# A change to a kernel

A Trainium2 kernel in raw Bass. Each change is traced through the code before it is run; then its result is given, and at the end why.

## The inputs

From the reference program:

~~~python
D_MODEL = 1024
BATCH = 1
SEQ = 512
DEPTH = 2
N_HEADS = D_MODEL // 128
HEAD_DIM = 64
ATTN_W = N_HEADS * 2 * HEAD_DIM
CONV_CH = D_MODEL
CONV_K = 31
D_FF = ((8 * D_MODEL // 3 + 255) // 256) * 256
NUM_BUCKETS = 32
MAX_DISTANCE = 128
Q_BLOCK = 128
N_BRANCH = 2
MIX_IN = 3 * ATTN_W + 2 * CONV_CH + N_BRANCH * D_MODEL
N_MOD = 9
EPS = 1e-6
kernel_name = "hybrid_diffattn_conformer_conv_macaron_adaln"
_drawn_inputs = setup_inputs
def setup_inputs(seed: int = 0) -> dict:
    key = jax.random.key(seed)
    ks = jax.random.split(key, 32)
    def nrm(k, shape, scale):
        return jax.random.normal(k, shape, jnp.float32) * scale
    def gain(k, shape):
        return 1.0 + 0.05 * jax.random.normal(k, shape, jnp.float32)
    L, D = DEPTH, D_MODEL
    return {
        "x": nrm(ks[0], (BATCH, SEQ, D), 1.0),
        "c": nrm(ks[1], (BATCH, D), 1.0),
        "ffn1_norm": gain(ks[2], (L, D)),
        "ffn1_w_in": nrm(ks[3], (L, D, 2 * D_FF), D ** -0.5),
        "ffn1_w_out": nrm(ks[4], (L, D_FF, D), D_FF ** -0.5),
        "mix_norm": gain(ks[5], (L, D)),
        "w_mix_in": nrm(ks[6], (L, D, MIX_IN), D ** -0.5),
        "lambda_q1": nrm(ks[7], (L, HEAD_DIM), 0.1),
        "lambda_k1": nrm(ks[8], (L, HEAD_DIM), 0.1),
        "lambda_q2": nrm(ks[9], (L, HEAD_DIM), 0.1),
        "lambda_k2": nrm(ks[10], (L, HEAD_DIM), 0.1),
        "subln_gain": gain(ks[11], (L, 2 * HEAD_DIM)),
        "w_attn_branch": nrm(ks[12], (L, ATTN_W, D), ATTN_W ** -0.5),
        "conv_dw": nrm(ks[13], (L, CONV_K, CONV_CH), CONV_K ** -0.5),
        "conv_dw_bias": nrm(ks[14], (L, CONV_CH), 0.02),
        "conv_ln_gain": gain(ks[15], (L, CONV_CH)),
        "conv_ln_bias": nrm(ks[16], (L, CONV_CH), 0.02),
        "w_conv_branch": nrm(ks[17], (L, CONV_CH, D), CONV_CH ** -0.5),
        "w_mix_out": nrm(ks[18], (L, D, D), D ** -0.5),
        "ffn2_norm": gain(ks[19], (L, D)),
        "ffn2_w_in": nrm(ks[20], (L, D, 2 * D_FF), D ** -0.5),
        "ffn2_w_out": nrm(ks[21], (L, D_FF, D), D_FF ** -0.5),
        "ada_w": nrm(ks[22], (L, D, N_MOD * D), 0.5 * D ** -0.5),
        "ada_b": nrm(ks[23], (L, N_MOD * D), 0.02),
        "rel_bias": nrm(ks[24], (N_HEADS, NUM_BUCKETS), 0.5),
        "final_norm": gain(ks[25], (D,)),
    }
def setup_inputs(seed=0):
    import zlib
    import numpy as np
    out = dict(_drawn_inputs(seed))
    spreads = {}
    factors = {'ffn1_norm': 5.051,
     'mix_norm': 4.316,
     'lambda_q1': 5.259,
     'lambda_k1': 59.56,
     'lambda_q2': 8.0,
     'lambda_k2': 8.0,
     'subln_gain': 6.356,
     'conv_dw_bias': 8.0,
     'conv_ln_gain': 6.245,
     'conv_ln_bias': 28.801,
     'ffn2_norm': 5.474}
    for name, (base, spread) in spreads.items():
        noise = np.random.default_rng([zlib.crc32(name.encode()), seed]).standard_normal(out[name].shape)
        drawn = base * np.exp(spread * noise) if base else spread * noise
        out[name] = __import__('jax').numpy.asarray(drawn.astype(out[name].dtype))
    for name, factor in factors.items():
        out[name] = (out[name] * factor).astype(out[name].dtype)
    return out
~~~

## The kernel

This version passes the check below. Parts that the changes do not touch are left out, as marked.

~~~python
import math
from contextlib import ExitStack
import numpy as np
import concourse.bass as bass
from concourse import mybir
from concourse.bass import ds
F32 = mybir.dt.float32
F32R = mybir.dt.float32r
ACT = mybir.ActivationFunctionType
AX = mybir.AxisListType
ALU = mybir.AluOpType
P = 128
D = 1024
TOK = 512
DEPTH = 2
HEADS = D // 128
HD = 64
CK = 31
# ... lines 19 to 24 left out
KT = D // P
FT = FF // P
QB = TOK // P
# ... lines 28 to 40 left out
    out, at = {}, 0
# ... lines 42 to 81 left out
def build(nc, a, onehot, out):
    ctx = ExitStack()
    names = {}
    def sem(name):
        if name not in names:
            names[name] = ctx.enter_context(nc.semaphore(name))
        return names[name]
    place = [(nc.sbuf_base + 31) // 32 * 32]
    def at(name, shape, dt, offset=None):
        size = int(np.prod(shape[1:])) * 4
        if offset is None:
            offset = place[0]
            place[0] += (size + 31) // 32 * 32
        assert offset + size <= nc.sbuf_usable_end - 64, name
        return nc.alloc_sbuf_tensor_at(name, shape, dt, offset=offset)
    KB = 1024
    X = at("x_res", [P, KT, TOK], F32)
    h0 = place[0]
    HHI = at("h_hi", [P, KT, TOK], F32R)
    HLO = at("h_lo", [P, KT, TOK], F32R)
# ... lines 102 to 109 stand in the diff
    t0 = place[0]
    T = [at(f"scaled{i}", [P, TOK], F32) for i in range(2)]
    JUNK = [at(f"row_junk{i}", [P, D], F32, t0 + i * 4 * KB) for i in range(2)]
    F = [at(f"full{i}", [P, TOK], F32) for i in range(2)]
    raw_at = place[0]
    ada_raw = [at(f"ada_raw{i}", [P, D], F32, None if i < 2 else r0 + 2 * FT * TOK * 4 + (i - 2) * 4 * KB)
               for i in range(4)]
    acc0 = place[0]
    ACC = at("ada_acc", [P, D], F32)
    OT = at("o_t", [P, TOK], F32)
# ... lines 120 to 128 left out
    MODC = at("modulation", [P, DEPTH * NMOD * KT], F32)
    AC = at("norm_scale", [P, 3, KT], F32)
    GC = at("gates", [P, 3, KT], F32)
    row_sq = at("row_squares", [P, QB], F32)
    row_var = at("row_variance", [P, QB], F32)
# ... lines 134 to 139 stand in the diff
    spare = at("spare", [P, 1], F32)
    eps = at("eps", [P, 1], F32)
    root_warm = at("root_warm", [P, 1], F32)
    minus_half = at("minus_half", [P, 1], F32)
    osum = at("o_square_sum", [P, QB], F32)
# ... lines 145 to 154 left out
    SHI = at("s_hi", [P, FT, TOK], F32R, r0)
    SLO = at("s_lo", [P, FT, TOK], F32R, r0 + FT * TOK * 4)
    AOHI = at("ao_hi", [P, KT, TOK], F32R, r0)
    AOLO = at("ao_lo", [P, KT, TOK], F32R, r0 + 16 * KB)
    C = at("conv", [P, KT, TOK], F32, r0 + 32 * KB)
    CHI = at("conv_hi", [P, KT, TOK], F32R, r0 + 32 * KB)
    GA = at("gate_a", [P, KT, TOK], F32, r0 + 48 * KB)
    MHI = at("merged_hi", [P, KT, TOK], F32R, r0 + 48 * KB)
    MLO = at("merged_lo", [P, KT, TOK], F32R, r0)
    ph = r0 + 64 * KB
    QHI = at("q_hi", [P, TOK], F32R, ph)
    KHI = at("k_hi", [P, TOK], F32R, ph + 2 * KB)
    QLO = at("q_lo", [P, TOK], F32R, raw_at)
    KLO = at("k_lo", [P, TOK], F32R, raw_at + 2 * KB)
    VT = at("v_t", [P, TOK], F32, ph + 4 * KB)
    V = at("v", [P, QB, P], F32, ph + 6 * KB)
    WT = at("weights_t", [P, QB, TOK], F32, ph + 8 * KB)
    GB = at("gate_b", [P, KT, TOK], F32, ph)
    CLO = at("conv_lo", [P, KT, TOK], F32R, ph + 16 * KB)
    PR = [[at(f"probs{par}_{m}", [P, (3 + par) * P], F32, ph + 16 * KB + par * 3 * KB + m * (3 + par) * 512)
           for m in range(2)] for par in range(2)]
    z0 = ph + 23 * KB
    Z = at("glu", [P, TOK + 32], F32, z0)
# ... lines 178 to 183 stand in the diff
    second_t = at("second_scaled", [P, TOK], F32, r0 + 74 * KB)
    ADA0 = at("ada_first", [P, KT, 2 * D], F32, r0)
    XS = at("x_rows", [P, QB, D], F32, r0 + 64 * KB)
    s0 = r0 + 80 * KB
    PV = [at(f"param_rows{l}", [P, P], F32, s0 + 512 * l) for l in range(DEPTH)]
# ... lines 189 to 196 left out
    CWR = at("tap_rows", [P, DEPTH, D], F32, h0 + 24 * KB)
# ... lines 198 to 200 left out
    bank = [ctx.enter_context(nc.psum_tensor(f"bank{i}", [P, TOK], F32)) for i in range(8)]
    G = bank[0:2]
    S = bank[2:4]
    TP = bank[4:6]
    O = bank[6]
    AUX = bank[7]
# ... lines 207 to 213 left out
    HHI2, HLO2 = flat(HHI), flat(HLO)
# ... lines 215 to 231 left out
    w_hi = [sem(f"w_hi_done{s}") for s in range(2)]
    w_lo = [sem(f"w_lo_done{s}") for s in range(2)]
    w_used = [sem(f"w_used{s}") for s in range(2)]
    acc_read = [sem(f"acc_read{b}") for b in range(2)]
    @block.sync
    def _(sp):
        def slab(pair, slot, src, n=8):
            sp.wait_ge(w_lo[slot], pair)
# ... lines 240 to 250 left out
        for s in range(2):
            sp.wait_ge(w_lo[s], 1)
# ... lines 253 to 281 left out
    def _(pool):
# ... lines 283 to 286 left out
        pool.memset(busy[:, :].bitcast(F32), 1.0).then_inc(sem("busy_ready"), 1)
# ... lines 288 to 335 left out
    def _(act):
        def w_hi_next(slot):
            act.wait_ge(w_raw[slot], 2 * 16)
            act.activation(whi_next[slot][:, :, :], raw[slot][:, :, :], ACT.Copy).then_inc(w_hi[slot], 1)
        def w_hi_third(slot):
            act.wait_ge(w_raw[slot], 3 * 16)
            act.wait_ge(sem("ada0_step"), KT + 3)
            act.activation(whi_third[slot][:, :, :], raw[slot][:, :, :], ACT.Copy).then_inc(w_hi[slot], 1)
        def w_hi_part(pair, slot, n=8, used=None):
            act.wait_ge(w_raw[slot], (pair + 1) * 16)
            act.wait_ge(w_used[slot], pair if used is None else used)
            act.activation(whi[slot][:, 0:n, :], raw[slot][:, 0:n, :], ACT.Copy).then_inc(w_hi[slot], 1)
        def root(aux, unit, scale=1.0):
# ... lines 349 to 351 left out
            act.activation(RSTD[:, :], AUX[:, :], ACT.Sqrt, bias=eps[:, 0:1], scale=scale).then_inc(sem("aux_read"), 1)
        def unit_split(u, b, first, hi, func, scale, bias):
            act.wait_ge(sem("unit_t"), u + 1)
            act.wait_ge(sem("unit_lo"), u if first else u - 1)
            act.activation(F[b][:, :], T[b][:, :], func, bias=bias, scale=scale).then_inc(sem("unit_f"), 1)
            act.activation(hi, T[b][:, :], func, bias=bias, scale=scale).then_inc(sem("unit_hi"), 1)
        def unit_hi(u, b, hi, bias=0.0):
            act.wait_ge(sem("unit_t"), u + 1)
            act.activation(hi, T[b][:, :], ACT.Identity, bias=bias).then_inc(sem("unit_hi"), 1)
        def norm_units(l, k, pair):
            first = l == 0 and k == 0
            if first:
# ... lines 364 to 366 left out
            for j in range(KT):
                if j < KT - 1:
                    act.wait_ge(sem("plain_read"), (l * 3 + k) * (KT - 1) + j + 1)
                elif first:
                    act.wait_ge(sem("plain_done"), 4)
                unit_hi(l * UNITS + UNIT_NORM[k] + j, j % 2, HHI[:, j, :],
# ... lines 373 to 378 stand in the diff
        def out_gain(j):
            if j >= 2:
                act.wait_ge(sem("yt_ready"), j - 1)
            act.activation(T[j % 2][:, :], X[:, j, :], ACT.Copy, scale=PT2[:, j:j + 1]).then_inc(sem("y_gained"), 1)
        def out_copy(j):
            act.wait_ge(sem("yt_ready"), j + 1)
            act.activation(YO[:, :, j * P:(j + 1) * P], TP[j % 2][:, :].rearrange("p (t c) -> p t c", c=P), ACT.Copy)\
# ... lines 386 to 400 left out
        act.activation(BR[:, 0:TOK], TP[1][:, :], ACT.Copy).then_inc(sem("br_copied"), 1)
        act.activation(BR[:, TOK:TOK + P], TP[0][:, 0:P], ACT.Copy).then_inc(sem("br_copied"), 1)
        act.wait_ge(sem("consts"), 3)
        for t in range(QB):
            act.wait_ge(sem("xp_ready"), 2 * t + 1)
            act.activation(X[:, 0:4, t * P:(t + 1) * P], S[0][:, :].rearrange("p (j t) -> p j t", t=P), ACT.Copy)\
                .then_inc(sem("x_front"), 1)
            if t < 2:
                act.wait_ge(sem("xp_ready"), 2 * t + 2)
                act.activation(X[:, 4:KT, t * P:(t + 1) * P], (S[1], AUX)[t][:, :].rearrange("p (j t) -> p j t", t=P), ACT.Copy)\
# ... lines 411 to 421 left out
        for l in range(DEPTH):
            act.activation(CW2[:, l * HEADS * CK:(l + 1) * HEADS * CK], TP[l][:, 0:HEADS * CK], ACT.Copy)\
                .then_inc(sem("cw_ready"), 1)
        for t in range(QB):
# ... lines 426 to 428 left out
            if t == 1:
                act.wait_ge(sem("rows_squared"), 1)
                w_hi_next(0)
        act.wait_ge(sem("rows_squared"), QB)
        act.activation(row_var[:, :], row_sq[:, :], ACT.Identity, bias=eps[:, 0:1], scale=1.0 / D).then_inc(sem("row_var"), 1)
        w_hi_next(1)
        act.wait_ge(sem("ssum_clear"), 1)
        act.wait_ge(sem("row_rstd"), 1)
        for t in range(QB):
            act.activation(SSUM[:, t * P:(t + 1) * P], ident[:, :], ACT.Copy, scale=row_rstd[:, t:t + 1]).then_inc(sem("row_sums"), 1)
        act.wait_ge(sem("aux_ready"), 1)
        act.activation(RSTD[:, :], AUX[:, :], ACT.Copy, scale=float(D)).then_inc(sem("aux_read"), 1)
# ... lines 441 to 444 left out
            src = bass.AP(src.tensor, src.offset + (P - 1), [[TOK + P - 1, P], [1, TOK]])
            act.dma_start(BT[:, :], src).then_inc(sem("bt_in"), 16)
        for l in range(DEPTH):
            for w in range(2):
                n_in, n_out = f"ffn{w + 1}_in", f"ffn{w + 1}_out"
# ... lines 450 to 455 stand in the diff
                    w_hi_part(3, 1, used=1)
                    act.wait_ge(sem("first_s"), 1)
                    act.activation(SHI[:, 0, :], F[0][:, :], ACT.Copy).then_inc(sem("s_hi"), 1)
                    act.wait_ge(w_used[0], 3)
                    act.wait_ge(sem("first_t"), 1)
# ... lines 461 to 464 left out
                    act.activation(SHI[:, 2, :], F[0][:, :], ACT.Copy).then_inc(sem("s_hi"), 1)
                    act.wait_ge(sem("second_s"), 1)
                    act.activation(SHI[:, 1, :], F[1][:, :], ACT.Copy).then_inc(sem("s_hi"), 1)
                else:
# ... lines 469 to 472 left out
                    act.activation(SHI[:, 0, :], F[0][:, :], ACT.Copy).then_inc(sem("s_hi"), 1)
                def ffn_tile(i, split=True, gate=G[0]):
# ... lines 475 to 482 left out
                    act.activation(tile(SHI2, i), F[0][:, :], ACT.Copy).then_inc(sem("s_hi"), 1)
                if l + w:
                    ffn_tile(1, False, TP[0])
# ... lines 486 to 494 left out
                last = l * 3 + 1 + 2 * w == DEPTH * 3
                def out_pair(i):
                    for m in range(6):
                        if m % 3 == 2:
                            square_x(l * USES + USE0[n_out] + i, m // 3, (l * 3 + 2 * w) * KT, i * 2 + m // 3)
                            if last:
# ... lines 501 to 523 left out
                def weights(i, hh):
                    act.wait_ge(sem("t_ready"), hh * 4 + (QB - i))
                    act.activation(WT[:, 0:i + 1, i * P:(i + 1) * P],
                                   TP[i % 2][:, 0:(i + 1) * P].rearrange("p (j t) -> p j t", t=P),
                                   ACT.Copy).then_inc(sem("wt_ready"), 1)
# ... lines 529 to 540 left out
                def head_hi(hh, hi):
                    act.wait_ge(sem("o_turned"), hh + 1)
                    act.activation(hi, AUX[:, :], ACT.Copy, scale=subg[:, ds(l, 1)]).then_inc(sem("ao_hi"), 1)
                def mix(h, first):
# ... lines 545 to 558 left out
                    if first:
                        act.wait_ge(sem("first_qk"), 2 * l + 2)
                        act.activation(QHI[:, :], F[1][:, :], ACT.Copy).then_inc(sem("qk_hi"), 1)
                        act.activation(KHI[:, :], SQ[:, :], ACT.Copy).then_inc(sem("qk_hi"), 1)
                    else:
                        weights(1, hh - 1)
                        w_hi_part(p + 1, 0)
                        act.activation(QHI[:, :], G[0][:, :], ACT.Copy, scale=-HD ** -0.5).then_inc(sem("qk_hi"), 1)
# ... lines 567 to 569 left out
                        act.activation(KHI[:, :], G[1][:, :], ACT.Copy).then_inc(sem("qk_hi"), 1)
                        head_scale(hh - 1)
                    w_hi_part(p + 2, 0)
                    act.activation(VT[:, :], G[0][:, :], ACT.Copy).then_inc(acc_read[0], 1)
# ... lines 574 to 578 left out
                    act.activation(T[1][:, :], G[1][:, :], ACT.Copy, scale=0.5).then_inc(acc_read[1], 1)
# ... lines 580 to 607 left out
                for j in range(KT):
# ... lines 609 to 627 left out
                    if j == LN_MEAN:
                        act.wait_ge(sem("aux_ready"), l * AUXN + AUX_MEAN + 1)
                        act.activation(F[1][:, :], AUX[:, :], ACT.Copy).then_inc(sem("aux_read"), 1)
                    conv_norm(j, 1)
                with act.Fori(0, KT // 2) as i:
                    for t in range(2):
                        w_hi_part(l * PAIRS + PAIR0["brb"] + i + 1, t)
                        act.wait_ge(sem("merged"), l * KT + i * 2 + (t + 1))
                        act.activation(tile(MHI2, i * 2 + t), F[t][:, :], ACT.Copy).then_inc(sem("m_hi"), 1)
# ... lines 637 to 642 left out
        act.activation(yroot[:, :], AUX[:, 0:QB], ACT.Sqrt, bias=eps[:, 0:1]).then_inc(sem("y_root"), 1)
        act.wait_ge(sem("y_rstd"), 1)
        for t in (2, 3):
            act.activation(YO[:, t, 0:D - P], YO[:, t, 0:D - P], ACT.Copy, scale=yrstd[:, t:t + 1]).then_inc(sem("y_scaled_act"), 1)
        act.wait_ge(sem("bt_in"), 16 * (DEPTH * HEADS + 1))
    @block.vector
    def _(dve):
        def w_lo_part(pair, slot, n=8):
            dve.wait_ge(w_hi[slot], pair + 1)
            dve.tensor_tensor(wlo[slot][:, 0:n, :], raw[slot][:, 0:n, :], whi[slot][:, 0:n, :].bitcast(F32),
                              ALU.subtract).then_inc(w_lo[slot], 1)
        def w_lo_next(slot):
            dve.wait_ge(w_hi[slot], 2)
            dve.wait_ge(sem("rows_squared"), 3 + slot)
            dve.tensor_tensor(wlo_next[slot][:, :, :], raw[slot][:, :, :], whi_next[slot][:, :, :].bitcast(F32),
                              ALU.subtract).then_inc(w_lo[slot], 1)
        def w_lo_third(slot):
            dve.wait_ge(w_hi[slot], 3)
            dve.tensor_tensor(wlo_third[slot][:, :, :], raw[slot][:, :, :], whi_third[slot][:, :, :].bitcast(F32),
                              ALU.subtract).then_inc(w_lo[slot], 1)
# ... lines 663 to 670 left out
        def unit_scale(u, b, first, src):
            dve.wait_ge(sem("unit_hi"), u if first else u - 1)
            dve.tensor_tensor(T[b][:, :], src, RSTD[:, :], ALU.mult).then_inc(sem("unit_t"), 1)
        def unit_gain(u, b, first, src, gain):
            dve.wait_ge(sem("unit_lo"), u if first else u - 1)
            dve.scalar_tensor_tensor(out=T[b][:, :], in0=src, scalar=gain, in1=RSTD[:, :],
                                     op0=ALU.mult, op1=ALU.mult).then_inc(sem("unit_t"), 1)
        def unit_lo(u, b, lo, hi, shift=None):
# ... lines 679 to 685 left out
        def unit_rest(u, b, lo, hi):
            dve.wait_ge(sem("unit_hi"), u + 1)
            dve.tensor_tensor(lo, F[b][:, :], hi.bitcast(F32), ALU.subtract).then_inc(sem("unit_lo"), 1)
# ... lines 689 to 701 left out
        def norm_units(l, k, pair, rows):
            first = l == 0 and k == 0
# ... lines 704 to 706 left out
            def low(j):
                unit_lo(u + j, j % 2, HLO[:, j, :], HHI[:, j, :], MODC[:, ds(l * (NMOD * KT) + (3 * k * KT + j), 1)])
            def read_bank(t):
                dve.wait_ge(w_used[t], pair + 1)
                dve.tensor_tensor((F[1], SQ)[t][:, :], G[t][:, :], RSTD[:, :], ALU.mult).then_inc(acc_read[t], 1)
            if first:
# ... lines 713 to 735 left out
                w_lo_part(pair + 1, 1)
            scaled(5)
            low(4)
            scaled(6)
            low(5)
# ... lines 741 to 751 stand in the diff
            dve.tensor_tensor(OT[:, :], TP[0][:, :], RSTD[:, :], ALU.mult).then_inc(sem("second_read"), 1)
            dve.tensor_tensor(BT[:, :], TP[1][:, :], RSTD[:, :], ALU.mult).then_inc(sem("second_read"), 1)
            dve.wait_ge(sem("first_gate"), 1)
            dve.wait_ge(sem("g_tanh"), 1)
            dve.scalar_tensor_tensor(out=T[1][:, :], in0=T[0][:, :], scalar=1.0, in1=F[1][:, :],
                                     op0=ALU.add, op1=ALU.mult).then_inc(sem("first_t"), 1)
            dve.wait_ge(sem("first_t"), 1)
            dve.scalar_tensor_tensor(out=F[0][:, :], in0=SQ[:, :], scalar=wshift[:, 1:2], in1=T[1][:, :],
                                     op0=ALU.add, op1=ALU.mult).then_inc(sem("first_s"), 1)
# ... lines 761 to 768 stand in the diff
            dve.wait_ge(sem("g_tanh"), 2)
            dve.scalar_tensor_tensor(out=T[1][:, :], in0=T[0][:, :], scalar=1.0, in1=G[0][:, :],
                                     op0=ALU.add, op1=ALU.mult).then_inc(acc_read[0], 1)
            dve.wait_ge(sem("second_gate"), 1)
            dve.wait_ge(sem("g_tanh"), 3)
            dve.scalar_tensor_tensor(out=second_t[:, :], in0=second_tanh[:, :], scalar=1.0, in1=OT[:, :],
                                     op0=ALU.add, op1=ALU.mult).then_inc(sem("second_t"), 1)
            dve.wait_ge(acc_read[0], 3)
# ... lines 777 to 785 stand in the diff
            dve.wait_ge(sem("s_hi"), 2)
            dve.tensor_tensor(SLO[:, 2, :], F[0][:, :], SHI[:, 2, :].bitcast(F32), ALU.subtract).then_inc(sem("s_lo"), 1)
            dve.wait_ge(sem("s_hi"), 3)
            dve.tensor_tensor(SLO[:, 1, :], F[1][:, :], SHI[:, 1, :].bitcast(F32), ALU.subtract).then_inc(sem("s_lo"), 1)
        def shift_columns(l, k):
            n = l * 3 + k
            sh = MODC[:, l * (NMOD * KT) + 3 * k * KT:l * (NMOD * KT) + (3 * k + 1) * KT]
            dve.tensor_copy(SHP[:, k, :, 0], sh).then_inc(sem("shift_parts"), 1)
            dve.wait_ge(sem("shift_parts"), 2 * n + 1)
            dve.tensor_tensor(SHP[:, k, :, 1], sh, SHP[:, k, :, 0].bitcast(F32), ALU.subtract).then_inc(sem("shift_parts"), 1)
# ... lines 796 to 799 left out
        def update_x(pair, slot, bank_use, t, k, j):
            dve.wait_ge(w_used[slot], pair + 1)
            dve.scalar_tensor_tensor(out=tile(X2, j), in0=G[t][:, :], scalar=GC[:, k, ds(j, 1)], in1=tile(X2, j),
                                     op0=ALU.mult, op1=ALU.add).then_inc(acc_read[t], 1)
        def add_square(n8, j):
            dve.wait_ge(sem("sq_ready"), n8 + j + 1)
            dve.wait_ge(sem("ssum_add"), n8 + j)
            dve.tensor_tensor(SSUM[:, :], SSUM[:, :], SQ[:, :], ALU.add).then_inc(sem("ssum_add"), 1)
        def ada_step(seq, k):
# ... lines 809 to 813 left out
            else:
                dve.wait_ge(sem("ada_step"), n)
                ins = dve.scalar_tensor_tensor(out=ACC[:, :], in0=ada_raw[k % 4][:, :], scalar=CA[:, k:k + 1],
                                               in1=ACC[:, :], op0=ALU.mult, op1=ALU.add)
            ins.then_inc(sem("ada_step"), 1)
        def chunk_parts(seq):
# ... lines 820 to 823 left out
            dve.tensor_reduce(RED[:, :], ACCT[:, :].rearrange("p (b r) -> p b r", r=32), AX.X, ALU.add)\
                .then_inc(sem("acc_parts"), 1)
        def first_parts(part, n):
            dve.wait_ge(sem("ada0_step"), (n + 1) * KT)
            dve.transpose(ACC[:, :], ACC0[:, part * D:(part + 1) * D]).then_inc(sem("first_turned"), 1)
# ... lines 829 to 838 left out
        def chunk_columns(layer, hc, turn):
            dve.wait_ge(sem("mod_summed"), turn + 1)
# ... lines 841 to 855 left out
        dve.tensor_copy(PT2[:, :], O[:, 0:2 * KT]).then_inc(sem("pt_ready"), 1)
# ... lines 857 to 862 left out
        def bias_table():
            dve.wait_ge(sem("tbp_ready"), 1)
            dve.tensor_scalar(TB[0:BUCKETS, :], TP[0][0:BUCKETS, 0:HEADS], -1.0, None, ALU.mult).then_inc(sem("tb_rows"), 1)
# ... lines 866 to 869 left out
        def first_step(part, name, k):
            acc, cut = ACC0[:, part * D:(part + 1) * D], slice(part * D, (part + 1) * D)
            dve.wait_ge(sem(f"ada0_{name}{k}"), 16)
            if k == 0:
                dve.tensor_scalar(acc, ADA0[:, 0, cut], CA[:, 0:1], None, ALU.mult).then_inc(sem("ada0_step"), 1)
                return
            dve.wait_ge(sem("ada0_step"), (1 - part) * KT + k)
            dve.scalar_tensor_tensor(out=acc, in0=ADA0[:, k, cut], scalar=CA[:, k:k + 1], in1=acc,
                                     op0=ALU.mult, op1=ALU.add).then_inc(sem("ada0_step"), 1)
# ... lines 879 to 884 left out
        for l in range(DEPTH):
            dve.wait_ge(sem("ptp_ready"), l + 2)
            dve.tensor_copy(PT[:, l * PC:(l + 1) * PC], TP[l][:, 0:PC]).then_inc(sem("pt_ready"), 1)
# ... lines 888 to 918 left out
        for l in range(DEPTH):
            for w in range(2):
# ... lines 921 to 924 left out
                    dve.wait_ge(sem("shift_read"), 2)
# ... lines 926 to 932 left out
                    dve.wait_ge(sem("shift_read"), 2 * (l * 3 + 2 * w + 1))
# ... lines 934 to 1003 left out
                last = l * 3 + 1 + 2 * w == DEPTH * 3
# ... lines 1005 to 1075 left out
                def mix(h, first):
# ... lines 1077 to 1115 left out
                        dve.wait_ge(sem("shift_read"), 2 * n + 2)
# ... lines 1117 to 1161 left out
                    dve.scalar_tensor_tensor(out=Z[:, PADL:PADL + TOK], in0=F[1][:, :], scalar=1.0, in1=T[1][:, :],
                                             op0=ALU.add, op1=ALU.mult).then_inc(sem("z_ready"), 1)
# ... lines 1164 to 1170 left out
                def add_ln(n):
                    dve.wait_ge(sem("lnsq"), l * KT + n + 1)
                    dve.wait_ge(sem("lnadd"), l * KT + n)
                    dve.tensor_tensor(SSUM[:, :], SSUM[:, :], (SQ, F[0])[n % 2][:, :], ALU.add).then_inc(sem("lnadd"), 1)
                for j in range(KT):
                    p = l * PAIRS + PAIR0["gb"] + j
                    for t in range(2):
                        if j >= KT // 2:
                            n = 2 * (j - KT // 2) + t
                            dve.wait_ge(w_used[t], p + 1)
                            dve.scalar_tensor_tensor(out=GA[:, n, :], in0=GA[:, n, :], scalar=1.0, in1=G[t][:, :],
                                                     op0=ALU.add, op1=ALU.mult).then_inc(acc_read[t], 1)
# ... lines 1183 to 1219 left out
                with dve.Fori(0, KT // 2) as i:
                    for t in range(2):
                        j = i * 2 + t
                        dve.wait_ge(w_used[t], l * PAIRS + PAIR0["brb"] + i + 1)
                        if t == 0:
                            dve.wait_ge(acc_read[1], l * USES + USE0["brb"] + i)
                        dve.scalar_tensor_tensor(out=T[t][:, :], in0=tile(GB2, j), scalar=1.0, in1=G[t][:, :],
                                                 op0=ALU.add, op1=ALU.mult).then_inc(acc_read[t], 1)
                        dve.wait_ge(acc_read[t], l * USES + USE0["brb"] + i + 1)
                        dve.wait_ge(sem("m_lo"), l * KT + j)
                        dve.tensor_tensor(F[t][:, :], tile(GA2, j), T[t][:, :], ALU.add).then_inc(sem("merged"), 1)
# ... lines 1231 to 1249 left out
        for t in (2, 0, 3, 1):
            dve.tensor_scalar(YO[:, t, j * P:D], TP[j % 2][:, t * P:(t + 1) * P], yrstd[:, t:t + 1], None, ALU.mult)\
# ... lines 1252 to 1256 left out
    def _(pe):
        def slab(pair, slot, acc, hi, lo, k0=0, n=8, first=True, last=True, ready=None, at=()):
            pe.wait_ge(w_hi[slot], pair + 1)
            pe.wait_ge(w_lo[slot], pair + 1)
            for k in range(n):
                if ready:
                    ready(k0 + k)
                if k in at:
                    at[k]()
                wh, wl = whi[slot][:, k, :], wlo[slot][:, k, :]
                pe.matmul(acc, wh, hi[:, k0 + k, :], start=first and k == 0, stop=False)
# ... lines 1268 to 1278 stand in the diff
                    if n == 0:
                        pe.wait_ge(w_hi[slot], pair + 1)
                        pe.wait_ge(w_lo[slot], pair + 1)
                        if banks is G:
                            pe.wait_ge(acc_read[slot], use)
                    if slot == 0:
                        ready(n)
# ... lines 1286 to 1294 stand in the diff
                    elif shift is not None and slot == 1:
                        mm.then_inc(sem("plain_read"), 1)
        def plain_slabs(pair, banks, weights, at={}):
            lag = 4
            for k in range(KT + lag):
                if k in at:
                    at[k]()
                for slot, n in ((1, k - lag), (0, k)):
                    if not 0 <= n < KT:
                        continue
                    if n == 0:
                        pe.wait_ge(w_hi[slot], pair + 1)
                        pe.wait_ge(w_lo[slot], pair + 1)
                        if banks is TP:
# ... lines 1309 to 1311 left out
                    wh, wl, acc = weights[0][slot][:, n, :], weights[1][slot][:, n, :], banks[slot][:, :]
                    pe.matmul(acc, wh, HHI[:, n, :], start=n == 0, stop=False)
                    pe.matmul(acc, wh, HLO[:, n, :], start=False, stop=False)
                    mm = pe.matmul(acc, wl, HHI[:, n, :], start=False, stop=n == KT - 1)
                    if n == KT - 1:
# ... lines 1317 to 1331 stand in the diff
                    if n == 0:
                        pe.wait_ge(w_hi[slot], 3)
                        pe.wait_ge(w_lo[slot], 3)
                        pe.wait_ge(acc_read[slot], 2)
                    if slot == 0:
# ... lines 1337 to 1354 stand in the diff
            pe.wait_ge(sem("scale0_ready"), 1)
            plain_slabs(1, TP, nexts, {4: lambda: norm_mean(0, 0),
                                       10: lambda: first_sum(1).then_inc(sem("mod_summed"), 1)})
# ... lines 1358 to 1364 stand in the diff
            pe.wait_ge(sem("shift_parts"), 2 * (n + 1))
# ... lines 1366 to 1372 stand in the diff
                pe.wait_ge(sem("y_copied"), j - 1)
            for t in range(QB):
                mm = pe.transpose(TP[j % 2][:, t * P:(t + 1) * P], T[j % 2][:, t * P:(t + 1) * P], ident[:, :])
            mm.then_inc(sem("yt_ready"), 1)
        def token_sums():
            pe.wait_ge(sem("ssum_add"), DEPTH * 3 * KT - 1)
            pe.wait_ge(sem("aux_read"), DEPTH * AUXN)
            for t in range(QB):
                pe.matmul(AUX[:, t:t + 1], SSUM[:, t * P:(t + 1) * P], invd[:, 0:1], start=t == 0, stop=False)
        def mean(aux, src):
            pe.wait_ge(sem("aux_read"), aux)
            pe.matmul(AUX[:, :], invd[:, :], src, start=True, stop=True).then_inc(sem("aux_ready"), 1)
# ... lines 1385 to 1388 left out
        def keep_busy(n, out):
            for _ in range(n):
                pe.matmul(out[:, :], busy[:, 0:P], busy[:, :], start=True, stop=True)
        def first_sum(n):
            pe.wait_ge(sem("first_parts"), n + 1)
            return pe.matmul(O[:, 0:D // 32], SELG[:, :], RED[:, :], start=True, stop=True)
        def mod_sum_parts(turn):
            pe.wait_ge(sem("acc_parts"), turn)
            pe.wait_ge(sem("modc_ready"), turn)
            pe.matmul(O[:, 0:D // 32], SELG[:, :], RED[:, :], start=True, stop=True).then_inc(sem("mod_summed"), 1)
        pe.wait_ge(sem("consts"), 3)
        pe.wait_ge(sem("rows2_in"), 32)
        pe.transpose(O[:, 0:2 * KT], PV2[0:2 * KT, :], ident[0:2 * KT, 0:2 * KT]).then_inc(sem("ptp_ready"), 1)
        pe.wait_ge(sem("busy_ready"), 1)
        keep_busy(6, G[0])
        pe.wait_ge(sem("table_in"), 32)
        pe.transpose(TP[0][0:BUCKETS, 0:HEADS], TBR[0:HEADS, :], ident[0:HEADS, 0:HEADS]).then_inc(sem("tbp_ready"), 1)
        pe.wait_ge(sem("tbx_ready"), 1)
        wide = TBX[0:BUCKETS + 1, :, :].rearrange("b h c -> b (h c)")
        pe.matmul(TP[1][:, :], wide, OH[0:BUCKETS + 1, 0:TOK], start=True, stop=True)
        pe.matmul(TP[0][:, 0:P], wide, OH[0:BUCKETS + 1, TOK:TOK + P], start=True, stop=True).then_inc(sem("br_ready"), 1)
        keep_busy(8, G[0])
        pe.wait_ge(sem("rows_in"), 16 * 8 * DEPTH)
        pe.wait_ge(sem("br_copied"), 2)
        for l in range(DEPTH):
            pe.transpose(TP[l][:, 0:PC], PV[l][0:PC, :], ident[0:PC, 0:PC]).then_inc(sem("ptp_ready"), 1)
        keep_busy(7, G[0])
        for n in range(2 * QB):
# ... lines 1417 to 1427 left out
            for j in range(4):
                mm = pe.transpose((S[0], (S[1], AUX)[t % 2])[half][:, j * P:(j + 1) * P], XS[:, t, (half * 4 + j) * P:(half * 4 + j + 1) * P],
                                  ident[:, :])
            mm.then_inc(sem("xp_ready"), 1)
        pe.wait_ge(sem("pt_ready"), 1 + DEPTH)
        pe.wait_ge(sem("taps_in"), 16 * 2 * DEPTH)
        for l in range(DEPTH):
            keep_busy(4, G[0])
            for h in range(HEADS):
                mm = pe.transpose(TP[l][:, h * CK:(h + 1) * CK], CWR[0:CK, l, h * P:(h + 1) * P], ident[0:CK, 0:CK])
            mm.then_inc(sem("tapsp_ready"), 1)
        keep_busy(3, G[0])
        for l in range(DEPTH):
            pe.wait_ge(sem("o_scaled"), l * HEADS * QB)
            for w in range(2):
# ... lines 1443 to 1465 left out
                last = l * 3 + 1 + 2 * w == DEPTH * 3
# ... lines 1467 to 1494 left out
                def turn_weights(i, hh):
# ... lines 1496 to 1501 left out
                    for j in range(i + 1):
                        mm = pe.transpose(TP[i % 2][:, j * P:(j + 1) * P], PR[i % 2][0][:, j * P:(j + 1) * P], ident[:, :])
                    mm.then_inc(sem("t_ready"), 1)
                def values(hh):
                    pe.wait_ge(sem("wt_ready"), hh * 4 + 4)
                    pe.wait_ge(sem("o_scaled"), hh * QB)
                    for t in range(QB):
                        for j in range(t + 1):
                            mm = pe.matmul(O[:, t * P:(t + 1) * P], WT[:, j, t * P:(t + 1) * P], V[:, j, :],
                                           start=(j == 0), stop=(j == t))
                    mm.then_inc(sem("o_ready"), 1)
                def turn_output(hh):
                    pe.wait_ge(sem("o_scaled"), (hh + 1) * QB)
                    pe.wait_ge(sem("ao_lo"), hh)
                    for t in range(QB):
                        mm = pe.transpose(AUX[:, t * P:(t + 1) * P], OT[:, t * P:(t + 1) * P], ident[:, :])
                    mm.then_inc(sem("o_turned"), 1)
                def mix(h, first):
# ... lines 1520 to 1522 left out
                    def scores(i):
                        si, n = hh * 4 + (QB - 1 - i), (i + 1) * P
                        pe.wait_ge(sem("max_done"), si * 2)
                        for term, (q, k) in enumerate(((QHI, KHI), (QHI, KLO), (QLO, KHI))):
                            for m in range(2):
                                mm = pe.matmul(S[m][:, 0:n], q[m * HD:(m + 1) * HD, i * P:(i + 1) * P],
                                               k[m * HD:(m + 1) * HD, 0:n], start=term == 0, stop=term == 2)
                        mm.then_inc(sem("s_ready"), 1)
                    def turn_v():
                        pe.wait_ge(acc_read[0], b + 2)
                        pe.wait_ge(sem("wt_ready"), hh * 4)
                        for j in range(QB):
                            mm = pe.transpose(TP[0][:, j * P:(j + 1) * P], VT[:, j * P:(j + 1) * P], ident[:, :])
# ... lines 1536 to 1538 left out
                        pe.wait_ge(sem("shift_read"), 2 * (l * 3 + 2))
# ... lines 1540 to 1571 left out
                last = l * HEADS + HEADS - 1
# ... lines 1573 to 1600 left out
        for t in range(QB):
            mm = pe.matmul(AUX[:, t:t + 1], SQ[:, t * P:(t + 1) * P], invd[:, 0:1], start=False, stop=t == QB - 1)
# ... lines 1603 to 1625 left out
~~~

## The check

Each version is built for the chip and then run in the instruction-level simulator with its race detector on. The run must end, and the outputs must be finite and agree with the reference within bounds. A version can fail by a data race, a semaphore race, a deadlock, NaN or inf, wrong values, a read of memory that it has not written, or a refusal by the build. The simulator fills memory that was never written with NaN and refuses most reads of bytes that still belong to an earlier tile.

## Change 1, to the kernel above

~~~diff
--- before.py
+++ after.py
@@ -102,8 +102,10 @@
     r0 = place[0]
     place[0] += 96 * KB
     raw = [at(f"w_raw{s}", [P, 8, P], F32) for s in range(2)]
+    w_at = place[0]
     whi = [at(f"w_hi{s}", [P, 8, P], F32R) for s in range(2)]
     wlo = [at(f"w_lo{s}", [P, 8, P], F32R) for s in range(2)]
+    w_both = [at(f"w_{part}_both", [P, 2, 8, P], F32R, w_at + i * 8 * KB) for i, part in enumerate(("hi", "lo"))]
     SQ = at("squares", [P, TOK], F32)
     SSUM = at("running_sum", [P, TOK], F32)
     RSTD = at("rstd", [P, TOK], F32)
@@ -134,6 +136,7 @@
     row_rstd = at("row_rstd", [P, QB], F32)
     SHP = at("shift_parts", [P, 3, KT, 2], F32R)
     wshift = at("w_shift", [P, 2], F32)
+    shift_rows = at("shift_rows", [P, 2 * P], F32)
     busy = at("busy", [P, TOK], F32R)
     wshift_next = at("w_shift_next", [P, 2], F32)
     CW = at("conv_taps", [P, DEPTH * HEADS, CK], F32)
@@ -178,6 +181,8 @@
     CAB = [at(f"conv_part{i}", [P, TOK], F32, z0 + 2176 + 2 * KB * i) for i in range(2)]
     whi_next = [at(f"w_hi_next{s}", [P, 8, P], F32R, r0 + 64 * KB + s * 4 * KB) for s in range(2)]
     wlo_next = [at(f"w_lo_next{s}", [P, 8, P], F32R, r0 + 72 * KB + s * 4 * KB) for s in range(2)]
+    next_both = [at(f"w_{part}_next_both", [P, 2, 8, P], F32R, r0 + (64 + i * 8) * KB) for i, part in enumerate(("hi", "lo"))]
+    shift_rows_next = at("shift_rows_next", [P, 2 * P], F32, r0 + 76 * KB)
     whi_third = [at(f"w_hi_third{s}", [P, 8, P], F32R, r0 + 16 * KB + s * 4 * KB) for s in range(2)]
     wlo_third = [at(f"w_lo_third{s}", [P, 8, P], F32R, r0 + 24 * KB + s * 4 * KB) for s in range(2)]
     second_tanh = at("second_tanh", [P, TOK], F32, r0 + 72 * KB)
@@ -373,6 +378,12 @@
                         MODC[:, ds(l * (NMOD * KT) + 3 * k * KT + j, 1)])
                 if j in ENTRY_SPLITS and not first:
                     w_hi_part(pair + 1, ENTRY_SPLITS[j])
+                if j == KT // 2:
+                    if first:
+                        act.wait_ge(w_used[1], 1)
+                    else:
+                        act.wait_ge(sem("shift_rows"), l * 3 + k)
+                    act.activation(shift_rows[0:2, :], S[0][0:2, 0:2 * P], ACT.Copy).then_inc(sem("shift_rows_copied"), 1)
         def plain_hi(n, j):
             act.wait_ge(sem("ac_ready"), n + 1)
             act.activation(tile(HHI2, j), tile(X2, j), ACT.Copy, scale=AC[:, n % 3, ds(j, 1)]).then_inc(sem("plain_hi"), 1)
@@ -450,6 +461,8 @@
                 norm_units(l, 2 * w, l * PAIRS + PAIR0[n_in])
                 if l + w == 0:
                     w_hi_part(3, 0, used=1)
+                    act.wait_ge(w_used[1], 2)
+                    act.activation(shift_rows_next[0:2, :], O[0:2, 0:2 * P], ACT.Copy).then_inc(sem("next_rows_copied"), 1)
                     act.wait_ge(sem("first_gate"), 1)
                     act.wait_ge(sem("unit_lo"), KT)
                     act.activation(T[0][:, :], F[1][:, :], ACT.Tanh, scale=0.5).then_inc(sem("g_tanh"), 1)
@@ -741,11 +754,9 @@
             scaled(7)
             low(6)
             low(7)
+            dve.wait_ge(sem("shift_sums"), l * 3 + k + 1)
             for t in range(2):
-                if first:
-                    dve.wait_ge(w_used[t], 1)
-                dve.tensor_scalar(wshift[:, t:t + 1], S[t][:, 0:1], S[t][:, 1:2], rows[t], ALU.add, ALU.mult)\
-                    .then_inc(sem("shift_read"), 1)
+                dve.tensor_scalar(wshift[:, t:t + 1], S[1][:, t:t + 1], rows[t], None, ALU.mult).then_inc(sem("shift_read"), 1)
         def first_gates():
             dve.tensor_scalar(F[1][:, :], F[1][:, :], wshift[:, 0:1], None, ALU.add).then_inc(sem("first_gate"), 1)
             w_lo_part(3, 0)
@@ -761,8 +772,8 @@
             w_lo_part(3, 1)
             dve.wait_ge(sem("s_hi"), 1)
             dve.tensor_tensor(SLO[:, 0, :], F[0][:, :], SHI[:, 0, :].bitcast(F32), ALU.subtract).then_inc(sem("s_lo"), 1)
-            dve.wait_ge(w_used[0], 2)
-            dve.tensor_scalar(wshift_next[:, 0:1], O[:, 0:1], O[:, 1:2], 1.0, ALU.add, ALU.mult).then_inc(sem("shift_read_next"), 1)
+            dve.wait_ge(sem("next_sums"), 1)
+            dve.tensor_copy(wshift_next[:, :], AUX[:, 0:2]).then_inc(sem("shift_read_next"), 1)
             dve.wait_ge(sem("shift_read_next"), 1)
             dve.wait_ge(sem("second_read"), 2)
             dve.tensor_scalar(OT[:, :], OT[:, :], wshift_next[:, 0:1], None, ALU.add).then_inc(sem("second_gate"), 1)
@@ -777,9 +788,6 @@
             dve.wait_ge(w_used[1], 3)
             dve.wait_ge(sem("s_lo"), 1)
             dve.tensor_tensor(F[0][:, :], G[1][:, :], T[1][:, :], ALU.mult).then_inc(acc_read[1], 1)
-            dve.tensor_scalar(wshift_next[:, 1:2], AUX[:, 0:1], AUX[:, 1:2], 1.0, ALU.add, ALU.mult)\
-                .then_inc(sem("shift_read_next"), 1)
-            dve.wait_ge(sem("shift_read_next"), 2)
             dve.wait_ge(sem("second_t"), 1)
             dve.scalar_tensor_tensor(out=F[1][:, :], in0=BT[:, :], scalar=wshift_next[:, 1:2], in1=second_t[:, :],
                                      op0=ALU.add, op1=ALU.mult).then_inc(sem("second_s"), 1)
@@ -1268,11 +1276,26 @@
                 pe.matmul(acc, wh, lo[:, k0 + k, :], start=False, stop=False)
                 mm = pe.matmul(acc, wl, hi[:, k0 + k, :], start=False, stop=last and k == n - 1)
             mm.then_inc(w_used[slot], 1)
+        def shift_product(n, shift, out, weights):
+            pe.matmul(out[0:2, 0:2 * P], SHP[:, shift, n, :], weights[0][:, :, n, :], start=n == 0, stop=False)
+            return pe.matmul(out[0:2, 0:2 * P], SHP[:, shift, n, :], weights[1][:, :, n, :], start=False, stop=n == KT - 1)
+        def shift_sums(out, rows):
+            for t in range(2):
+                mm = pe.matmul(out[:, t:t + 1], rows[0:2, t * P:(t + 1) * P], busy[0:2, 0:1].bitcast(F32), start=True, stop=True)
+            return mm
+        def entry_sums(n):
+            pe.wait_ge(sem("shift_rows_copied"), n + 1)
+            shift_sums(S[1], shift_rows).then_inc(sem("shift_sums"), 1)
         def two_slabs(pair, use, ready, shift=None, at={}, banks=G, weights=(whi, wlo)):
             lag = 4
             for k in range(KT + lag):
                 if k in at:
                     at[k]()
+                if shift is not None and lag < k < KT:
+                    for n in range(3 * (k - lag - 1), min(3 * (k - lag), KT)):
+                        mm = shift_product(n, shift, S[0], w_both)
+                    if k == KT - 1:
+                        mm.then_inc(sem("shift_rows"), 1)
                 for slot, n in ((1, k - lag), (0, k)):
                     if not 0 <= n < KT:
                         continue
@@ -1286,9 +1309,6 @@
                     wh, wl, acc = weights[0][slot][:, n, :], weights[1][slot][:, n, :], banks[slot][:, :]
                     pe.matmul(acc, wh, HHI[:, n, :], start=n == 0, stop=False)
                     pe.matmul(acc, wh, HLO[:, n, :], start=False, stop=False)
-                    if shift is not None:
-                        pe.matmul(S[slot][:, 0:2], wh, SHP[:, shift, n, :], start=n == 0, stop=False)
-                        pe.matmul(S[slot][:, 0:2], wl, SHP[:, shift, n, :], start=False, stop=n == KT - 1)
                     mm = pe.matmul(acc, wl, HHI[:, n, :], start=False, stop=n == KT - 1)
                     if n == KT - 1:
                         mm.then_inc(w_used[slot], 1)
@@ -1317,15 +1337,15 @@
                         mm.then_inc(sem("plain_done"), 1)
                     elif pair == 1 and slot == 1:
                         mm.then_inc(sem("plain_read"), 1)
-        def shift_product(slot, n, out, weights):
-            pe.matmul(out[:, 0:2], weights[0][slot][:, n, :], SHP[:, 0, n, :], start=n == 0, stop=False)
-            mm = pe.matmul(out[:, 0:2], weights[1][slot][:, n, :], SHP[:, 0, n, :], start=False, stop=n == KT - 1)
-            if n == KT - 1:
-                mm.then_inc(w_used[slot], 1)
-        def third_pair(banks, weights, products):
+        def third_pair(banks, weights):
             lag = 4
             turn = 0
             for k in range(KT + lag):
+                if k == 6:
+                    entry_sums(0)
+                if k == 10:
+                    pe.wait_ge(sem("next_rows_copied"), 1)
+                    shift_sums(AUX, shift_rows_next).then_inc(sem("next_sums"), 1)
                 for slot, n in ((1, k - lag), (0, k)):
                     if not 0 <= n < KT:
                         continue
@@ -1337,18 +1357,24 @@
                         pe.wait_ge(sem("unit_lo"), n + 1)
                     wh, wl, acc = weights[0][slot][:, n, :], weights[1][slot][:, n, :], banks[slot][:, :]
                     pe.matmul(acc, wh, HHI[:, n, :], start=n == 0, stop=False)
-                    for part in range(2):
-                        i = 2 * turn + part
-                        out, pair_weights = products[i // KT]
-                        shift_product(i // KT % 2, i % KT, out, pair_weights)
-                        if part == 0:
-                            pe.matmul(acc, wh, HLO[:, n, :], start=False, stop=False)
+                    if turn < lag:
+                        for m in (2 * turn, 2 * turn + 1):
+                            last = shift_product(m, 0, S[0], w_both)
+                        if turn == lag - 1:
+                            last.then_inc(w_used[0], 1)
+                    elif turn < lag + KT:
+                        last = shift_product(turn - lag, 0, O, next_both)
+                        if turn == lag + KT - 1:
+                            last.then_inc(w_used[0], 1)
+                    rest = pe.matmul(acc, wh, HLO[:, n, :], start=False, stop=False)
+                    if turn in (lag - 1, lag + KT - 1):
+                        rest.then_inc(w_used[1], 1)
                     mm = pe.matmul(acc, wl, HHI[:, n, :], start=False, stop=n == KT - 1)
-                    turn += 1
                     if n == KT - 1:
                         mm.then_inc(w_used[slot], 1)
                     if k < lag:
-                        keep_busy(2, S[1])
+                        keep_busy(1, S[1])
+                    turn += 1
         def first_entry():
             nexts, thirds = (whi_next, wlo_next), (whi_third, wlo_third)
             plain_slabs(0, G, (whi, wlo))
@@ -1358,7 +1384,7 @@
             keep_busy(6, S[0])
             pe.wait_ge(sem("shift_parts"), 2)
             pe.wait_ge(sem("aux_read"), 1)
-            third_pair(G, thirds, ((S[0], (whi, wlo)), (S[1], (whi, wlo)), (O, nexts), (AUX, nexts)))
+            third_pair(G, thirds)
         def entry(l, k, name):
             n = l * 3 + k
             pair, use = l * PAIRS + PAIR0[name], l * USES + USE0[name]
@@ -1366,7 +1392,7 @@
             two_slabs(pair, use, lambda j: pe.wait_ge(sem("plain_lo"), n * KT + j + 1), k,
                       {3: lambda: norm_mean(l * AUXN + AUX_NORM[k], n * KT)})
             two_slabs(pair + 1, use + 1, lambda j: pe.wait_ge(sem("unit_lo"), l * UNITS + UNIT_NORM[k] + j + 1),
-                      banks=G if name == "mix" else TP)
+                      at={6: lambda: entry_sums(n)}, banks=G if name == "mix" else TP)
         def turn_rows(j):
             pe.wait_ge(sem("y_gained"), j + 1)
             if j >= 2:
~~~

### Trace

1. Hunks in order.
- Allocation: `w_both` aliases `whi`/`wlo` from `w_at`, and `shift_rows` adds 1 KiB. `next_both` aliases the next weights, and `shift_rows_next` sits at r0+76 KiB.
- ACT: at j == 4 of `norm_units` it copies S[0][0:2, 0:256] to `shift_rows`. After `w_hi_part(3, 0, used=1)` it copies O[0:2, 0:256] to `shift_rows_next`.
- DVE: it waits on `shift_sums` and reads S[1][:, 0:2]. `wshift_next` becomes one copy from AUX[:, 0:2], and the second `shift_read_next` increment and its wait are gone.
- PE: new `shift_product`, `shift_sums` and `entry_sums`. The products move in `two_slabs` and in `third_pair`, and `entry` gains `at={6: ...}`.

2. Do the alias views match? Each whi/wlo tile is 8·128·4 = 4096 bytes, a multiple of 32. Hence whi0, whi1, wlo0, wlo1 lie at w_at+0, 4, 8 and 12 KiB. `w_both[i]` is at +8i KiB with slot stride 4 KiB, so it matches. `next_both` starts at r0+64 and r0+72 KiB, the same as `whi_next[0]` and `wlo_next[0]`. The views agree byte for byte.

3. Space: growth is 1 KiB plus nothing for the explicit offsets. Lines 120 to 128 and 145 to 154 are left out, so the total cannot be formed. This stays a small open risk.

4. Is the arithmetic the same? The stationary operand is SHP[:, shift, n, :], [128, 2], and the moving one is [128, 2, 128], giving [2, 256] fp32, 1 KiB in one bank. Row 0 holds the shift's high part times W and row 1 the low part, with hi and lo weights both added over n = 0..7. `shift_sums` takes rows[0:2, t*P:(t+1)*P] as stationary and ones from `busy`, giving [128, 1] in column t, the sum of both rows for slot t. `busy` is set to 1.0 by the pool, and PE waits for `busy_ready` early. DVE multiplies by `rows[t]`, as before. `wshift_next` formerly multiplied by 1.0, so a plain copy is equal.

5. Does `start=True` for t = 1 harm column 0? The Trainium skill's page on PSUM says that it clears bits over the bank and quadrants, not data, and nothing accumulates onto column 0 afterwards. Both columns hold their sums. The products start at n == 0 on quadrant 0 of S[0] and keep that bank to themselves until n == 7.

6. Operand legality: K=128 F32R on both sides for the products, K=2 F32 on both sides for the sums (`busy` is bitcast). ACT reads PSUM and writes SBUF, and so does DVE. All start partitions are 0. The output is written as two dimensions and the moving operand as three, with 256 elements each; the Trainium skill gives no rule against that.

7. `two_slabs` with shift, by hand. k=4 makes slot 1 wait for its w_hi and w_lo. Products run at k=5 (n 0,1,2), k=6 (3,4,5) and k=7 (6,7, because min(9,8)=8). All eight are issued, both slots are ready, and `shift_rows` rises once. w_used[0] rises later in k=7 and w_used[1] at k=11. Matmuls complete in program order, so no converter can overwrite either slot before the products have read it.

8. Counts: `shift_rows` rises once for each of entries n=1..5, and ACT waits l*3+k = n. `shift_rows_copied` rises once per entry including the first, and PE waits n+1. `shift_sums` likewise, and DVE waits n+1. All agree. May ACT overwrite `shift_rows` while PE still reads the last ones? The `shift_rows` increment of entry n follows the previous `shift_sums` on PE, so that is closed.

9. `third_pair` by hand. k=0..3 give turns 0..3, with products m = 0..7 into S[0]. At turn 3 w_used[0]=1 on the last product and w_used[1]=1 on the following matmul. k=4 has turns 4,5; k=5 6,7; k=6 8,9; k=7 10,11. Turns 4..11 make next products 0..7 into O. At turn 11 w_used[0]=2, w_used[1]=2, then slot 0's own end gives w_used[0]=3. Slot 1 ends at turn 15, giving 3. The totals match the waits 1, 2, 3.

10. O is now written from turn 4 instead of turn 8. Has DVE finished its read of `first_sum(1)`? PE waits `shift_parts` ≥ 2 first. `shift_columns` reads MODC, whose shift half must come from that sum, and the second part follows it, so the read of O is behind. The conversion lines are left out, but the data dependence requires it. AUX is written at k=10, after `aux_read` ≥ 1.

11. Bank overlap: ACT reads S[0] after w_used[1] ≥ 1, while PE's `keep_busy(1, S[1])` and the sums go to S[1]. ACT reads O after w_used[1] ≥ 2, with no further O product. DVE reads S[1] after the sums at k=6, when the busy matmuls (k<4) are over. The attention's scores wait for `shift_read`, 2*(l*3+2), and ACT's S[0] read is behind PE's own `shift_rows_copied` wait. The next entry's S[0] write waits for `shift_parts`, which DVE issues after its shift reads.

12. Does `shift_rows_next` destroy live weights? It covers r0+76..77 KiB, inside `wlo_next[1]`. ACT writes it only after w_used[1] ≥ 2, attached after the last product of `next_both`. `second_tanh` and `second_t` end at 76 KiB. SLO tile 16 starts at 44+32 = 76 KiB, but it comes many slabs later, behind PE's own progress.

13. Deadlock in the first entry? ACT at j=4 waits for turn 3. Turn 3 needs unit_lo ≥ 4, hence unit_hi ≥ 4, already issued by ACT. The third weights' conversion is not inside ACT's loop body; it stands before it. PE k=6 needs ACT's copy at j=4. DVE after `low(7)` waits for the k=6 sums, and k=5 needs only unit_lo 6. ACT then waits for turn 11 (unit_lo 8), copies O, and k=10 goes on. DVE's `next_sums` comes after `first_s` and `w_lo_part(3, 1)`, none of which PE needs for k=10. No cycle.

14. Later entries: ACT waits at j=4 for an increment of the first slab, which uses no unit data. PE's k=6 of the second slab needs w_hi and w_lo of pair+1 for both slots; DVE's `w_lo_part(pair + 1, 1)` stands before `scaled(5)`. ACT's splits stand in its own loop. With G as banks, acc_read comes from `read_bank`, whose call is in left-out lines before `scaled(5)` or earlier; DVE's new wait is after `low(7)`, so it does not hold that back.

15. Removed increment: `shift_read_next` now reaches 1. The printed waits ask for 1 only. A waiter for 2 in left-out lines cannot be seen. DVE's second use of `wshift_next[:, 1:2]` is behind the wait for 1, which covers both columns.

16. Weighing: no printed access fails. The riskiest new access is ACT's write of `shift_rows_next` over `wlo_next[1]`, closed by `act.wait_ge(w_used[1], 2)`. Open remainders are the space total and hidden waiters. The version is expected to pass.

Verdict before the run: it passes the check (chance of passing: 85 in 100).

### Result

The version read memory that it had not written, or went out of bounds.

~~~text
RuntimeError: Attempt to read data for sbuf tensor w_hi_both_58 (id: 15) accessed memory that's potentially conflicting with
  - w_hi0_54 (line 96, 
~~~

## Trying a fix

The read is through `w_hi_both_58` (id 15); the conflicting tensor is `w_hi0_54`, whose line 96 is the `return nc.alloc_sbuf_tensor_at` in `at`. The message is cut there. `w_hi_part` writes `whi[slot]`, so those bytes belong to `w_hi0`; `shift_product` then reads them through the separately allocated `w_both`, which nothing writes. Step 2 matched the addresses, but equal addresses do not make one tensor. The new `w_both` line set this off. `w_lo_both` has the same slip, and so has `next_both` over `whi_next` and `wlo_next`. A repair must let writers and readers share one tensor. Allocating the pair once and slicing each slot from it does so at the allocation and keeps the product over both slots; splitting the product would undo the change.

~~~diff
--- before.py
+++ after.py
@@ -103,8 +103,6 @@
     place[0] += 96 * KB
     raw = [at(f"w_raw{s}", [P, 8, P], F32) for s in range(2)]
-    w_at = place[0]
-    whi = [at(f"w_hi{s}", [P, 8, P], F32R) for s in range(2)]
-    wlo = [at(f"w_lo{s}", [P, 8, P], F32R) for s in range(2)]
-    w_both = [at(f"w_{part}_both", [P, 2, 8, P], F32R, w_at + i * 8 * KB) for i, part in enumerate(("hi", "lo"))]
+    w_both = [at(f"w_{part}_both", [P, 2, 8, P], F32R) for part in ("hi", "lo")]
+    whi, wlo = [[both[:, s, :, :] for s in range(2)] for both in w_both]
     SQ = at("squares", [P, TOK], F32)
     SSUM = at("running_sum", [P, TOK], F32)
@@ -180,7 +178,6 @@
     Z = at("glu", [P, TOK + 32], F32, z0)
     CAB = [at(f"conv_part{i}", [P, TOK], F32, z0 + 2176 + 2 * KB * i) for i in range(2)]
-    whi_next = [at(f"w_hi_next{s}", [P, 8, P], F32R, r0 + 64 * KB + s * 4 * KB) for s in range(2)]
-    wlo_next = [at(f"w_lo_next{s}", [P, 8, P], F32R, r0 + 72 * KB + s * 4 * KB) for s in range(2)]
     next_both = [at(f"w_{part}_next_both", [P, 2, 8, P], F32R, r0 + (64 + i * 8) * KB) for i, part in enumerate(("hi", "lo"))]
+    whi_next, wlo_next = [[both[:, s, :, :] for s in range(2)] for both in next_both]
     shift_rows_next = at("shift_rows_next", [P, 2 * P], F32, r0 + 76 * KB)
     whi_third = [at(f"w_hi_third{s}", [P, 8, P], F32R, r0 + 16 * KB + s * 4 * KB) for s in range(2)]
~~~

Every printed write and read of these weights now goes through one tensor per part, at the same addresses, so no second owner remains. Space and semaphore counts do not change. The new risk is that `whi[slot]` is a slice of a tensor and is sliced again. A later fault that the stopped run hid is the larger risk; recounting `w_used` and the copy counts shows none. Chance of passing: 82 in 100.

The patched version passed the check.

The pass confirms that shared tensors end the refusal, not that the `next_both` hunk was needed as well; no chip ran it. Addresses, waits and instructions stay the same, so the patch only quiets the check. "splitting the product would undo the change" is too strong: two `[2, 128]` products per weight part would lose the joint product but keep `SHP` stationary and `shift_rows`.

## Why change 1 failed

The rule that decides the case comes from the stated check, "refuses most reads of bytes that still belong to an earlier tile": ownership goes by the tensor that wrote the bytes, not by their address. Before the change, the printed lines wrote and read each weight tile under one name, such as `whi[slot]` or `whi_next[slot]`.

The order was already held by the waits on `w_hi` and `w_lo`, so by the code only the checker objects.

The trace in hindsight. Step 2 stops short. Its offsets are right, but that equal addresses suffice was assumed; who writes those bytes under the name `w_both` was never asked. In the printed code `w_both` appears only as an operand of `shift_product`. The older overlays contrast with this: `QHI` and `SHI`, for instance, are written by ACT under the names used to read them.

Step 6 judged the products' shapes and dtypes, and step 12 looked at `shift_rows_next` over `wlo_next[1]`, a write under its own name before its read. Neither returned to the aliases. Step 16 is therefore false where it says that no printed access fails, since the reads of `w_both` in `shift_product` are printed, and it ranked the wrong access as riskiest. The patched version keeps that access, `shift_rows_next` at `r0 + 76 * KB`, and passed. The recount of turns and semaphores in steps 7 to 9 holds, and the arithmetic of step 4 stands too.

To carry over. When a change adds a second allocation over existing SBUF bytes to read them in another view, check that the bytes it reads were last written through that same tensor; matching addresses and waits do not satisfy this checker, while slices of one tensor do.
